# A change to a kernel

A Trainium2 kernel in raw Bass. Each change is traced through the code before it is run; then its result is given, and at the end why.

## The inputs

From the reference program:

~~~python
D_MODEL = 1024
BATCH = 1
SEQ = 1024
DEPTH = 1
ATT_HEADS = 16
ATT_KV_HEADS = 4
ATT_HEAD_DIM = 64
ATT_WINDOW = 128
ATT_BLOCK = 128
ROPE_THETA = 10000.0
MLSTM_HEADS = 4
MLSTM_V_DIM = D_MODEL // MLSTM_HEADS
MLSTM_QK_DIM = MLSTM_V_DIM // 2
MLSTM_CHUNK = 128
MLSTM_CONV = 4
D_FF = 2816
RMS_EPS = 1e-5
ATT_Q_W = ATT_HEADS * ATT_HEAD_DIM
ATT_KV_W = ATT_KV_HEADS * ATT_HEAD_DIM
ML_QK_W = MLSTM_HEADS * MLSTM_QK_DIM
ML_V_W = MLSTM_HEADS * MLSTM_V_DIM
SPLITS = (ATT_Q_W, ATT_KV_W, ATT_KV_W, ML_QK_W, ML_QK_W, ML_V_W, ML_V_W,
          MLSTM_HEADS, MLSTM_HEADS, D_MODEL, D_MODEL)
IN_PROJ_W = sum(SPLITS)
kernel_name = "hybrid_swa_sink_mlstm_macaron"
_drawn_inputs = setup_inputs
def setup_inputs(seed: int = 0) -> dict:
    key = jax.random.key(seed)
    ks = jax.random.split(key, 24)
    f32 = jnp.float32
    def nrm(k, shape, scale):
        return jax.random.normal(k, shape, f32) * scale
    def gain(k, shape):
        return 1.0 + 0.02 * jax.random.normal(k, shape, f32)
    L = DEPTH
    return {
        "x": jax.random.normal(ks[0], (BATCH, SEQ, D_MODEL), f32),
        "ffn1_norm": gain(ks[1], (L, D_MODEL)),
        "ffn1_w_gate": nrm(ks[2], (L, D_MODEL, D_FF), D_MODEL ** -0.5),
        "ffn1_w_up": nrm(ks[3], (L, D_MODEL, D_FF), D_MODEL ** -0.5),
        "ffn1_w_down": nrm(ks[4], (L, D_FF, D_MODEL), D_FF ** -0.5),
        "mix_norm": gain(ks[5], (L, D_MODEL)),
        "w_in": nrm(ks[6], (L, D_MODEL, IN_PROJ_W), D_MODEL ** -0.5),
        "b_i": nrm(ks[7], (L, MLSTM_HEADS), 0.1),
        "b_f": jnp.linspace(3.0, 6.0, MLSTM_HEADS, dtype=f32)[None, :] + nrm(ks[8], (L, MLSTM_HEADS), 0.1),
        "attn_sinks": nrm(ks[9], (L, ATT_HEADS), 1.0),
        "conv_w": nrm(ks[10], (L, MLSTM_CONV, 2 * ML_QK_W), MLSTM_CONV ** -0.5),
        "conv_b": nrm(ks[11], (L, 2 * ML_QK_W), 0.01),
        "head_norm": gain(ks[12], (L, ML_V_W)),
        "w_att": nrm(ks[13], (L, ATT_Q_W, D_MODEL), ATT_Q_W ** -0.5),
        "w_mlstm": nrm(ks[14], (L, ML_V_W, D_MODEL), ML_V_W ** -0.5),
        "w_out": nrm(ks[15], (L, D_MODEL, D_MODEL), D_MODEL ** -0.5),
        "ffn2_norm": gain(ks[16], (L, D_MODEL)),
        "ffn2_w_gate": nrm(ks[17], (L, D_MODEL, D_FF), D_MODEL ** -0.5),
        "ffn2_w_up": nrm(ks[18], (L, D_MODEL, D_FF), D_MODEL ** -0.5),
        "ffn2_w_down": nrm(ks[19], (L, D_FF, D_MODEL), D_FF ** -0.5),
        "final_norm": gain(ks[20], (D_MODEL,)),
    }
def setup_inputs(seed=0):
    import zlib
    import numpy as np
    out = dict(_drawn_inputs(seed))
    spreads = {}
    factors = {'ffn1_norm': 5.741,
     'mix_norm': 5.124,
     'b_i': 64.0,
     'attn_sinks': 64.0,
     'conv_b': 64.0,
     'head_norm': 176.139,
     'ffn2_norm': 27.091,
     'final_norm': 25.673}
    for name, (base, spread) in spreads.items():
        noise = np.random.default_rng([zlib.crc32(name.encode()), seed]).standard_normal(out[name].shape)
        drawn = base * np.exp(spread * noise) if base else spread * noise
        out[name] = __import__('jax').numpy.asarray(drawn.astype(out[name].dtype))
    for name, factor in factors.items():
        out[name] = (out[name] * factor).astype(out[name].dtype)
    return out
~~~

## The kernel

This version passes the check below. Parts that the changes do not touch are left out, as marked.

~~~python
from contextlib import ExitStack
import numpy as np
import concourse.bass as bass
from concourse import mybir
from concourse.alu_op_type import AluOpType as ALU
ACT = mybir.ActivationFunctionType
F32 = mybir.dt.float32
F32R = mybir.dt.float32r
P = 128
D = 1024
S = 1024
KT = D // P
HALF = 512
F = 2816
FT = F // P
PAIRS = FT // 2
EPS = 1e-5
FFN_UNITS = 3 * FT
C_GAIN = 0
C_EPS = 32
C_HN = 33
C_BI, C_BF = 41, 42
C_CONV = 43
N_COLS = C_CONV + 5 * 8
HEADS, KV_HEADS, HD = 16, 4, 64
GROUP = HEADS // KV_HEADS
MH = 4
DV = D // MH
DK = DV // 2
NA = DV + 1
NB = S // P
BIG = 1e30
N_ROPE, N_RAW, N_CONV = 10, 18, 8
Z_TILES = N_ROPE + N_RAW + N_CONV
PROJ_UNITS = 1 + Z_TILES
U_PROJ = FFN_UNITS
U_BLK = U_PROJ + PROJ_UNITS
U_MERGE = U_BLK + 2 * NB
U_FFN2 = U_MERGE + 3 * KT
M_PROJ = 2 * FT
M_BLK = M_PROJ + PROJ_UNITS
M_MERGE = M_BLK + 2 * NB
M_FFN2 = M_MERGE + 3 * KT
class Lin:
    def __init__(self, reg, m=1, a=0):
        self.reg, self.m, self.a = reg, m, a
    def __mul__(self, k):
        return Lin(self.reg, self.m * k, self.a * k)
    def __add__(self, k):
        return Lin(self.reg, self.m, self.a + k)
    __radd__ = __add__
    def __sub__(self, k):
        return self + -k
def val(v):
    return v.reg * v.m + v.a if isinstance(v, Lin) else v
def hybrid_layer(nc, w_stream, x_t, cols, ident_d, sinks, rope_cs, masks, mask_big, sel_head, sel_last,
                 out, zs, gs, att_s, mem_s, x_s):
    with ExitStack() as ctx:
        e = ctx.enter_context
        base = [(nc.sbuf_base + 31) // 32 * 32]
        def at(name, shape, dt, offset):
            return nc.alloc_sbuf_tensor_at(name, shape, dt, offset=offset)
        def sb(name, shape, dt):
            t = at(name, shape, dt, base[0])
            size = 4
            for n in shape[1:]:
                size *= n
            base[0] += (size + 31) // 32 * 32
            return t
# ... lines 70 to 78 left out
        rstd_b = sb("rstd_b", [P, S], F32)
# ... lines 80 to 83 left out
        col = sb("col", [P, N_COLS], F32)
# ... lines 85 to 90 left out
        ps = [e(nc.psum_tensor(f"ps{i}", [P, S], F32)) for i in range(4)]
        def sem(name):
            return e(nc.semaphore(name))
        s_const = sem("s_const")
        s_x = [sem(f"s_x{i}") for i in range(KT)]
        s_ones = sem("s_ones")
        s_w = [sem(f"s_w{i}") for i in range(2)]
        s_whi = sem("s_whi")
        s_wlo = sem("s_wlo")
        s_unit = sem("s_unit")
        s_gs = sem("s_gs")
        s_silu = sem("s_silu")
        s_us = sem("s_us")
        s_h = sem("s_h")
        s_hhi = sem("s_hhi")
        s_hlo = sem("s_hlo")
        s_down = sem("s_down")
        s_xadd = sem("s_xadd")
        s_ahi = sem("s_ahi")
        s_alo = sem("s_alo")
        s_sq = sem("s_sq")
        s_acc = sem("s_acc")
        s_ss = sem("s_ss")
        s_root = sem("s_root")
        s_nr = sem("s_nr")
        s_rc = sem("s_rc")
        s_rbc = sem("s_rbc")
        s_rb = sem("s_rb")
        s_out = sem("s_out")
        s_fin = sem("s_fin")
        def load_unit(sp, n, slot, first=False):
            if not first:
                sp.wait_ge(s_wlo, val(n - 1))
            sp.dma_start(w_raw[slot][:], w_stream[val(n)]).then_inc(s_w[slot], 16)
        def load_units(sp, start, count):
            with sp.Fori(0, count // 2) as reg:
                i = Lin(reg)
                for j in range(2):
                    load_unit(sp, i * 2 + (start + j), (start + j) % 2)
            if count % 2:
                load_unit(sp, start + count - 1, (start + count - 1) % 2)
        def split_hi(act, n, slot, done=None):
            act.wait_ge(s_w[slot], val((n - slot) * 8 + 16 if isinstance(n, int) else n * 8 + (16 - 8 * slot)))
            if done is not None:
                act.wait_ge(done[0], val(done[1]))
            nc.scalar.copy(w_hi[slot][:], w_raw[slot][:]).then_inc(s_whi, 1)
        def split_lo(dve, n, slot):
            dve.wait_ge(s_whi, val(n + 1))
            nc.vector.tensor_tensor(w_lo[slot][:], w_raw[slot][:], w_hi[slot][:].bitcast(F32),
                                    ALU.subtract).then_inc(s_wlo, 1)
        def products(pe, out_ps, slot, hi, lo, k_wait=None, ks=(0, KT)):
            for k in range(*ks):
                if k_wait is not None:
                    pe.wait_ge(k_wait[0], val(k_wait[1] + k + 1))
                w = slice(k * P, (k + 1) * P)
                for i, (wt, a) in enumerate(((w_hi, hi), (w_hi, lo), (w_lo, hi))):
                    for t in range(2):
                        mm = nc.tensor.matmul(out_ps[:, t * HALF:(t + 1) * HALF], wt[slot][:, w],
                                              a[:, k, t * HALF:(t + 1) * HALF],
                                              start=(k == 0 and i == 0), stop=(k == KT - 1 and i == 2))
            if ks[1] == KT:
                mm.then_inc(s_unit, 1)
        def pe_sums(pe, norm):
            pe.wait_ge(s_acc, KT * (norm + 1) - (norm == 3))
            for j in range(KT):
                mm = nc.tensor.matmul(ps[2][:, j:j + 1], sqacc[:, j * P:(j + 1) * P], ones[:],
                                      start=(j == 0), stop=(norm < 3), skip_group_check=True)
            if norm == 3:
                pe.wait_ge(s_sq, (KT - 1) * (norm + 1))
                for j in range(KT):
                    mm = nc.tensor.matmul(ps[2][:, j:j + 1], sq[(KT - 2) % 2][:, j * P:(j + 1) * P], ones[:],
                                          start=False, stop=True, skip_group_check=True)
            mm.then_inc(s_ss, 1)
        def pe_spread(pe, norm):
            pe.wait_ge(s_rc, val(norm + 1))
            for j in range(KT):
                mm = nc.tensor.matmul(ps[3][:, j * P:(j + 1) * P],
                                      rstd_c[:, j:j + 1].to_broadcast([P, P]), ident[:],
                                      start=(j % 4 == 0), stop=True, skip_group_check=True)
                if j == KT - 1 or (norm == 3 and j == KT // 2 - 1):
                    mm.then_inc(s_rbc, 1)
        def act_norm_tile(act, norm, d, hi, ready):
            act.wait_ge(ready[0], ready[1])
            if hi is not None:
                g = C_GAIN + norm * KT + d
                nc.scalar.activation(hi[:, d, :], x[:, d, :], ACT.Copy,
                                     scale=col[:, g:g + 1]).then_inc(s_ahi, 1)
            if d == 0:
                if norm > 0:
# ... lines 180 to 185 left out
        def act_root(act, norm):
            act.wait_ge(s_ss, val(norm + 1))
            nc.scalar.activation(root[:], ps[2][:, 0:KT], ACT.Sqrt, bias=col[:, C_EPS:C_EPS + 1],
                                 scale=1.0 / D).then_inc(s_root, 1)
        def act_stats(act, norm):
            act_root(act, norm)
            act.wait_ge(s_rbc, val(norm + 1))
            nc.scalar.copy(rstd_b[:], ps[3][:]).then_inc(s_rb, 1)
        def dve_norm_tile(dve, norm, d, hi, lo):
            g = C_GAIN + norm * KT + d
            dve.wait_ge(s_ahi, val(KT * norm + d + 1))
            nc.vector.scalar_tensor_tensor(lo[:, d, :], x[:, d, :], col[:, g:g + 1],
                                           hi[:, d, :].bitcast(F32), ALU.mult,
                                           ALU.subtract).then_inc(s_alo, 1)
        def dve_stats(dve, norm):
            dve.wait_ge(s_root, val(norm + 1))
            nc.vector.reciprocal(rstd_c[:], root[:]).then_inc(s_nr, 1)
            nc.vector.tensor_scalar(ssv[:], ps[2][:, 0:KT], 1.0 / D, EPS, ALU.mult, ALU.add).then_inc(s_nr, 1)
            dve.wait_ge(s_nr, 5 * norm + 2)
            nc.vector.tensor_tensor(ssv[:], ssv[:], rstd_c[:], ALU.mult).then_inc(s_nr, 1)
            dve.wait_ge(s_nr, 5 * norm + 3)
            nc.vector.tensor_tensor(ssv[:], ssv[:], rstd_c[:], ALU.mult).then_inc(s_nr, 1)
            dve.wait_ge(s_nr, 5 * norm + 4)
            nc.vector.tensor_scalar(ssv[:], ssv[:], -0.5, 1.5, ALU.mult, ALU.add).then_inc(s_nr, 1)
            dve.wait_ge(s_nr, 5 * norm + 5)
            nc.vector.tensor_tensor(rstd_c[:], rstd_c[:], ssv[:], ALU.mult).then_inc(s_rc, 1)
        def pool_norm(pool, norm):
            for d in range(1, KT - (norm == 3)):
                pool.wait_ge(s_sq, (KT - 1) * norm + d)
                pool.wait_ge(s_acc, KT * norm + d)
                nc.gpsimd.tensor_tensor(sqacc[:], sqacc[:], sq[(d - 1) % 2][:], ALU.add).then_inc(s_acc, 1)
        class Ffn:
            def __init__(self, index, unit0, m0, norm, act, hidden):
                self.unit0, self.m0, self.norm = unit0, m0, norm
                self.hi, self.lo = act
                self.h_hi, self.h_lo = hidden
                self.f0 = FT * index
                self.a0 = PAIRS * KT * index
            def slot(self, n):
                return (self.unit0 + n) % 2
        def pe_down(pe, o, n, slot, p, par, half, first=False):
            pe.wait_ge(s_wlo, val(n + 1))
            pe.wait_ge(s_hlo, val(p * 2 + (o.f0 + 2)))
            for dd in range(4):
                d_ps = ps[2 + dd % 2]
                if not (first and dd < 2):
                    pe.wait_ge(s_xadd, val(p * KT + (o.a0 + 4 * half + dd - 1)))
                for j in range(2):
                    w = slice(j * HALF + dd * P, j * HALF + (dd + 1) * P)
# ... lines 235 to 240 left out
        def pe_ffn(pe, o):
            for n in range(4):
# ... lines 243 to 247 left out
                if n == 3:
                    pe.wait_ge(s_rb, val(o.norm + 1))
                if n == 0:
                    products(pe, ps[0], o.slot(0), o.hi, o.lo, k_wait=(s_alo, KT * o.norm))
# ... lines 252 to 259 left out
            def pair(n, p, par, first=False):
                for j in range(2):
                    pe.wait_ge(s_wlo, val(n + (3 * j + 1)))
                    pe.wait_ge(s_gs, val(p * 2 + (o.f0 + j)))
                    products(pe, ps[0], o.slot(j), o.hi, o.lo)
                    pe.wait_ge(s_wlo, val(n + (3 * j + 2)))
                    pe.wait_ge(s_us, val(p * 2 + (o.f0 + j)))
                    products(pe, ps[1], o.slot(j + 1), o.hi, o.lo)
                    pe_down(pe, o, n + (3 * j + 2), o.slot(j), p - 1, 1 - par, j, first and j == 0)
# ... lines 269 to 276 left out
        def act_silu(act, o, f):
            act.wait_ge(s_gs, val(f + (o.f0 + 1)))
            nc.scalar.activation(t_a[:], t_a[:], ACT.Silu).then_inc(s_silu, 1)
        def act_hhi(act, o, f, hslot):
            act.wait_ge(s_h, val(f + (o.f0 + 1)))
            nc.scalar.copy(o.h_hi[:, hslot, :], t_b[:]).then_inc(s_hhi, 1)
        def act_ffn(act, o, tail):
            for n in range(4):
                split_hi(act, o.unit0 + n + 2, o.slot(n), (s_unit, o.m0 + n + 1))
                if n == 0:
                    act_stats(act, o.norm)
                if n % 2 == 0:
                    act_silu(act, o, n // 2)
                else:
                    act_hhi(act, o, n // 2, n // 2)
            def pair(n, p, par, last=False):
                for j in range(2):
                    f = p * 2 + j
                    split_hi(act, n + (3 * j + 2), o.slot(j), (s_unit, p * 4 + (o.m0 + 2 * j + 1)))
                    act_silu(act, o, f)
                    split_hi(act, n + (3 * j + 3), o.slot(j + 1), (s_unit, p * 4 + (o.m0 + 2 * j + 2)))
                    act_hhi(act, o, f, 2 * par + j)
                    if not (last and j == 1):
                        split_hi(act, n + (3 * j + 4), o.slot(j), (s_down, p * KT + (o.a0 + 4 * j - 4)))
            pair(o.unit0 + 4, 1, 1)
            pair(o.unit0 + 10, 2, 0)
            with act.Fori(0, (PAIRS - 3) // 2) as reg:
                i = Lin(reg)
                for j in range(2):
                    pair(i * 12 + (o.unit0 + 16 + 6 * j), i * 2 + (3 + j), 1 - j)
            tail(act)
        def dve_gs(dve, o, f, src, wait):
            if wait:
                dve.wait_ge(s_h, val(f + o.f0))
            nc.vector.tensor_tensor(t_a[:], src[:], rstd_b[:], ALU.mult).then_inc(s_gs, 1)
        def dve_us(dve, o, f, src, wait):
            if wait:
                dve.wait_ge(s_hlo, val(f + o.f0))
            nc.vector.tensor_tensor(t_b[:], src[:], rstd_b[:], ALU.mult).then_inc(s_us, 1)
        def dve_h(dve, o, f):
            dve.wait_ge(s_silu, val(f + (o.f0 + 1)))
            dve.wait_ge(s_us, val(f + (o.f0 + 1)))
            nc.vector.tensor_tensor(t_b[:], t_b[:], t_a[:], ALU.mult).then_inc(s_h, 1)
        def dve_hlo(dve, o, f, hslot):
            dve.wait_ge(s_hhi, val(f + (o.f0 + 1)))
            nc.vector.tensor_tensor(o.h_lo[:, hslot, :], t_b[:], o.h_hi[:, hslot, :].bitcast(F32),
                                    ALU.subtract).then_inc(s_hlo, 1)
        def dve_xadd(dve, o, p, d):
            dve.wait_ge(s_down, val(p * KT + (o.a0 + d + 1)))
            dve.wait_ge(s_xadd, val(p * KT + (o.a0 + d - 7) if not isinstance(p, int) or p else o.a0))
            nc.vector.scalar_tensor_tensor(x[:, d, :], ps[2 + d % 2][:], 0.5, x[:, d, :],
                                           ALU.mult, ALU.add).then_inc(s_xadd, 1)
        def dve_ffn(dve, o, tail):
            if o.norm == 2:
                dve.wait_ge(s_xfin, KT)
            for n in range(4):
                split_lo(dve, o.unit0 + n + 2, o.slot(n))
                if n == 0:
                    dve_stats(dve, o.norm)
                    dve.wait_ge(s_rb, val(o.norm + 1))
                if n % 2 == 0:
                    dve_gs(dve, o, n // 2, ps[n], n > 0)
                else:
                    dve_us(dve, o, n // 2, ps[n], n > 1)
                    dve_h(dve, o, n // 2)
                    dve_hlo(dve, o, n // 2, n // 2)
            def pair(n, p, par, last=False):
                for j in range(2):
                    f = p * 2 + j
                    split_lo(dve, n + (3 * j + 2), o.slot(j))
                    dve.wait_ge(s_unit, val(p * 4 + (o.m0 + 2 * j + 1)))
                    dve_gs(dve, o, f, ps[0], True)
                    split_lo(dve, n + (3 * j + 3), o.slot(j + 1))
                    dve.wait_ge(s_unit, val(p * 4 + (o.m0 + 2 * j + 2)))
                    dve_us(dve, o, f, ps[1], True)
                    dve_xadd(dve, o, p - 1, 4 * j)
                    dve_h(dve, o, f)
                    dve_xadd(dve, o, p - 1, 4 * j + 1)
                    dve_hlo(dve, o, f, 2 * par + j)
                    for dd in range(2, 4):
                        dve_xadd(dve, o, p - 1, 4 * j + dd)
                    split_lo(dve, n + (3 * j + 4), o.slot(j))
            pair(o.unit0 + 4, 1, 1)
            pair(o.unit0 + 10, 2, 0)
            with dve.Fori(0, (PAIRS - 3) // 2) as reg:
                i = Lin(reg)
                for j in range(2):
                    pair(i * 12 + (o.unit0 + 16 + 6 * j), i * 2 + (3 + j), 1 - j)
            tail(dve)
        def dve_ffn_tail(dve, o, hi, lo):
            p = PAIRS - 1
            for d in range(KT):
                dve_xadd(dve, o, p, d)
                if hi is not None:
                    if d > 0:
                        dve_norm_tile(dve, o.norm + 1, d - 1, hi, lo)
                    if d == 3 or d == 7:
                        split_lo(dve, o.unit0 + FFN_UNITS + d // 4, o.slot(d // 4))
            if hi is not None:
                dve_norm_tile(dve, o.norm + 1, KT - 1, hi, lo)
        def act_ffn_tail(act, o, hi):
            last = o.a0 + KT * (PAIRS - 1)
            for d in range(KT):
                act_norm_tile(act, o.norm + 1, d, hi, (s_xadd, last + d + 1))
                if hi is not None and (d == 3 or d == 7):
                    split_hi(act, o.unit0 + FFN_UNITS + d // 4, o.slot(d // 4), (s_down, last + d + 1))
        def region(start, end):
            top = [start]
            def take(name, shape, dt=F32):
                size = 4
                for n in shape[1:]:
                    size *= n
                t = at(name, shape, dt, top[0])
                top[0] += (size + 31) // 32 * 32
                assert top[0] <= end, (name, top[0] - end)
                return t
            return take
# ... lines 394 to 474 left out
        N_BCONST = 6
# ... lines 476 to 478 left out
            def units(first, count):
                with pe.Fori(0, count // 2) as reg:
                    i = Lin(reg, 2)
                    for j in range(2):
                        ee = i + (first + j)
                        pe.wait_ge(s_wlo, val(ee + (U_PROJ + 1)))
                        if first + j >= 2:
                            pe.wait_ge(s_z, val(ee - 1))
                        products(pe, ps[(first + j) % 2], (U_PROJ + first + j) % 2, ra_hi, ra_lo)
# ... lines 488 to 507 left out
        def act_rope(act, ee, par, first=False):
            act.wait_ge(s_z, val(ee + 1))
            if not first:
                act.wait_ge(s_y, val(ee - 1))
            for q in range(4):
                o = q ^ 1
                nc.scalar.copy(swapped[32 * q:32 * q + 32, :],
                               z[par][32 * o:32 * o + 32, 3:3 + S]).then_inc(s_swap, 1)
        def act_proj(act):
# ... lines 517 to 526 left out
            def raw(first, count):
                with act.Fori(0, count // 2) as reg:
                    for j in range(2):
                        ee = Lin(reg, 2, first + j)
                        split_hi(act, ee + (U_PROJ + 2), (first + j) % 2, (s_unit, ee + (M_PROJ + 1)))
            raw(11, 2)
            with act.Fori(0, N_CONV // 2) as reg:
                for j in range(2):
# ... lines 535 to 539 left out
                    else:
                        nc.scalar.activation(y[0][:], y[0][:], ACT.Silu).then_inc(s_csilu, 1)
                        act.wait_ge(s_csilu, val(Lin(reg, 1, 1)))
                        nc.scalar.activation(y[0][:], y[0][:], ACT.Copy,
                                             scale=float(DK) ** -0.5).then_inc(s_y, 1)
            raw(21, 2)
            act_rows1(act)
# ... lines 547 to 552 left out
        def act_rows1(act):
            act.wait_ge(s_row, 3)
            nc.scalar.activation(r_t[:], rz_f[:], ACT.Abs).then_inc(s_rowa, 1)
            act.wait_ge(s_rowa, 1)
            nc.scalar.activation(r_t[:], r_t[:], ACT.Exp, scale=-1.0).then_inc(s_rowa, 1)
            act.wait_ge(s_rowa, 2)
            nc.scalar.activation(r_t[:], r_t[:], ACT.Ln, bias=1.0).then_inc(s_rowa, 1)
        def act_rows2(act):
            for i, (q, scale) in enumerate(((32, 1.0), (64, 1.0), (96, -1.0))):
                act.wait_ge(s_row, 17)
                nc.scalar.activation(rows[q:q + MH, :], rows[q:q + MH, :], ACT.Exp,
                                     scale=scale).then_inc(s_rowa, 1)
        def dve_rows0(dve):
            dve.wait_ge(s_unit, M_PROJ + 1)
            nc.vector.tensor_tensor(rz_f[:], ps[0][32:32 + MH, :], rstd_b[32:32 + MH, :],
                                    ALU.mult).then_inc(s_row, 1)
            dve.wait_ge(s_row, 1)
            nc.vector.tensor_tensor(rz_i[:], ps[0][0:MH, :], rstd_b[0:MH, :], ALU.mult).then_inc(s_z, 1)
        def dve_rows1(dve):
            dve.wait_ge(s_z, 1)
            nc.vector.tensor_scalar(rz_i[:], rz_i[:], col[0:MH, C_BI:C_BI + 1], None,
                                    ALU.add).then_inc(s_row, 1)
            nc.vector.tensor_scalar(rz_f[:], rz_f[:], col[0:MH, C_BF:C_BF + 1], None,
                                    ALU.add).then_inc(s_row, 1)
            nc.vector.memset(rows[:], 0.0).then_inc(s_row, 1)
            nc.vector.memset(r_d[:], 1.0).then_inc(s_row, 1)
            dve.wait_ge(s_row, 5)
            d_starts = r_d[:].rearrange("h (c l) -> h c l", l=P)
            nc.vector.memset(d_starts[:, :, 0:1], 0.0).then_inc(s_row, 1)
            nc.vector.memset(r_mp[:], 0.0).then_inc(s_row, 1)
# ... lines 583 to 613 left out
        def dve_cols(dve):
            dve.wait_ge(s_rt, 1)
            nc.vector.tensor_copy(cb_all[:, :, 0:4, :],
                                  ps[2][:].rearrange("p (c k l) -> p c k l", c=NB, k=4)[:, :, :, 0:MH]
                                  ).then_inc(s_cb, 1)
        def dve_z(dve, ee, par):
            dve.wait_ge(s_unit, val(ee + (M_PROJ + 1)))
            nc.vector.tensor_tensor(z[par][:, 3:3 + S], ps[par][:], rstd_b[:], ALU.mult).then_inc(s_z, 1)
        def y_free(dve, ee, slot, peeled):
            if not peeled:
                dve.wait_ge(s_st[slot], val(ee * 8 + (-8 if slot else -16)))
        def dve_proj(dve):
            split_lo(dve, U_PROJ + 2, U_PROJ % 2)
            dve_stats(dve, 1)
            dve.wait_ge(s_rb, 2)
            dve_rows0(dve)
            nc.vector.memset(z[0][:, 0:3], 0.0).then_inc(s_pad, 1)
# ... lines 631 to 644 left out
            def raw(ee, par):
                split_lo(dve, ee + (U_PROJ + 2), par)
                dve.wait_ge(s_unit, val(ee + (M_PROJ + 1)))
                y_free(dve, ee, par, False)
                nc.vector.tensor_tensor(y[par][:], ps[par][:], rstd_b[:], ALU.mult).then_inc(s_z, 1)
            rope(1, 1, True)
            rope(2, 0, True)
# ... lines 652 to 679 left out
            def raws(first, count):
                with dve.Fori(0, count // 2) as reg:
                    for j in range(2):
                        raw(Lin(reg, 2, first + j), (1 + j) % 2)
# ... lines 684 to 694 left out
            def store(ee, par, ready):
                sp.wait_ge(ready[0], val(ready[1]))
                sp.dma_start(zs[val(ee - 1)], y[par][:]).then_inc(s_st[par], 16)
            def tick(ee, k, ready):
                load_unit(sp, ee + (U_PROJ + 2), k % 2)
                store(ee - 1, 1 - k % 2, ready)
# ... lines 701 to 735 left out
        def lin(n, k, c):
            return n * k + c
        def pcol(g):
            return (g % 2) * HALF + (g // 2) * 2 * P
        def pe_htt(pe, n):
            pe.wait_ge(b["hn"], val(n))
            for t in range(KT):
                mm = nc.tensor.transpose(ps[3][:, t * P:(t + 1) * P], hn[:, t * P:(t + 1) * P], ident[:])
            mm.then_inc(b["htt"], 1)
        def pe_block(pe, n, first=False):
            def scores(j):
                for g in range(GROUP):
                    o = ps[1 + j % 2][:, pcol(g):pcol(g) + 2 * P]
                    nc.tensor.matmul(o, q_hl[:, GROUP * j + g, :], k_hi[:, j, :], start=True, stop=False,
                                     skip_group_check=True)
                    mm = nc.tensor.matmul(o, q_hl[0:HD, GROUP * j + g, :], k_lo[0:HD, j, :], start=False,
                                          stop=True, skip_group_check=True)
                mm.then_inc(b["s"], 1)
            def turn_p(j):
                pe.wait_ge(b["pn"], val(lin(n, 4, j + 1)))
                for t in range(1, 2 * GROUP, 2) if first else range(2 * GROUP):
                    mm = nc.tensor.transpose(ps[1 + j % 2][:, t * P:(t + 1) * P],
                                             sm[j % 2][:, t * P:(t + 1) * P], ident[:])
                mm.then_inc(b["pt"], 1)
            def weigh_v(j):
                pe.wait_ge(b["pte"], val(lin(n, 4, j + 1)))
                if j >= 2:
                    pe.wait_ge(b["on"], val(lin(n, 8, 2 * j - 2)))
                o = ps[3][:, (1 - j % 2) * HALF:(2 - j % 2) * HALF]
                p_t = ptb[j % 2][:].rearrange("p (g k q) -> p g k q", g=GROUP, k=2)
                for k in ((1,) if first else (0, 1)):
                    mm = nc.tensor.matmul(o.rearrange("p (g q) -> p g q", g=GROUP), vnat[:, k, j, :, :],
                                          p_t[:, :, k, :], start=(first or k == 0), stop=(k == 1))
                mm.then_inc(b["pv"], 1)
            def gate(c, k0, k1):
                if k0 == 0:
                    pe.wait_ge(s_wlo, val(lin(n, 2, U_BLK + c + 1)))
                products(pe, ps[0], (U_BLK + c) % 2, ra_hi, ra_lo, ks=(k0, k1))
# ... lines 774 to 843 left out
        def act_keys(act, n):
            if not isinstance(n, int) or n:
                act.wait_ge(b["s"], val(lin(n, 4, 0)))
            act.wait_ge(b["zql"], val(lin(n, 128, 128)))
            nc.scalar.copy(k_hi[:, :, 0:P], k_hi[:, :, P:2 * P]).then_inc(b["kp"], 1)
            nc.scalar.copy(q_hl[:], zq[:]).then_inc(b["kh"], 1)
            act.wait_ge(b["kp"], val(lin(n, 1, 1)))
            nc.scalar.copy(k_hi[:, :, P:2 * P], zk[:]).then_inc(b["kh"], 1)
        def dve_keys(dve, n):
            dve.wait_ge(b["kh"], val(lin(n, 2, 2)))
            nc.vector.tensor_tensor(q_hl[HD:P, :, :], zq[HD:P, :, :], q_hl[HD:P, :, :].bitcast(F32),
                                    ALU.subtract).then_inc(b["ql"], 1)
            nc.vector.tensor_copy(k_lo[0:HD, :, 0:P], k_lo[0:HD, :, P:2 * P].bitcast(F32)).then_inc(b["klp"], 1)
            dve.wait_ge(b["klp"], val(lin(n, 1, 1)))
            nc.vector.tensor_tensor(k_lo[0:HD, :, P:2 * P], zk[0:HD], k_hi[0:HD, :, P:2 * P].bitcast(F32),
                                    ALU.subtract).then_inc(b["ql"], 1)
        def pool_hn(pool, n):
            pool.wait_ge(b["lv"], val(lin(n, 2, 0)))
            nc.gpsimd.tensor_tensor(yy[:], y0[:], y0[:], ALU.mult).then_inc(b["ns"], 1)
            pool.wait_ge(b["ns"], val(lin(n, 5, -4)))
            pool.wait_ge(b["dd"], val(lin(n, 5, 0)))
            nc.gpsimd.tensor_tensor(yy[:], yy[:], half_var[:], ALU.mult).then_inc(b["ns"], 1)
            pool.wait_ge(b["ns"], val(lin(n, 5, -3)))
            nc.gpsimd.tensor_tensor(yy[:], yy[:], three_halves[:], ALU.add).then_inc(b["ns"], 1)
            pool.wait_ge(b["ns"], val(lin(n, 5, -2)))
            nc.gpsimd.tensor_tensor(yc[:], yy[:], y0[:], ALU.mult).then_inc(b["ns"], 1)
            pool.wait_ge(b["ns"], val(lin(n, 5, -1)))
            nc.gpsimd.tensor_tensor(scl[:], yc[:], rn[:], ALU.mult).then_inc(b["ns"], 1)
            pool.wait_ge(b["ns"], val(lin(n, 5, 0)))
            nc.gpsimd.tensor_tensor(hn[:].rearrange("p (h v) -> p h v", h=MH), nd[:, :, 0:DV],
                                    scl[:].unsqueeze(2).to_broadcast([P, MH, DV]),
                                    ALU.mult).then_inc(b["hn"], 1)
        def act_hte(act, n):
            act.wait_ge(b["htt"], val(n))
            if not isinstance(n, int) or n > 1:
                act.wait_ge(b["hts"], val(lin(n, 16, -16)))
            nc.scalar.copy(ht[:], ps[3][:]).then_inc(b["hte"], 1)
        def act_att_hi(act, k):
            act.wait_ge(s_ld[k % 4], 16 * (k // 4 + 1))
            act.wait_ge(s_unit, M_MERGE)
            nc.scalar.copy(ra_hi[:, k, :], att_stage[k % 4][:]).then_inc(s_fhi, 1)
        def dve_att_lo(dve, k):
            dve.wait_ge(s_fhi, k + 1)
            nc.vector.tensor_tensor(ra_lo[:, k, :], att_stage[k % 4][:], ra_hi[:, k, :].bitcast(F32),
                                    ALU.subtract).then_inc(s_flo, 1)
        def load_att(sp, k):
            if k >= 4:
                sp.wait_ge(s_flo, k - 3)
            sp.dma_start(att_stage[k % 4][:], att_s[k, :, P:]).then_inc(s_ld[k % 4], 16)
        def act_block(act, n, first=False, last=False):
            def exps(j):
                act.wait_ge(b["nm"], val(lin(n, 4, j + 1)))
                for g in range(GROUP):
                    h = GROUP * j + g
                    p = sm[j % 2][:, pcol(g):pcol(g) + 2 * P]
                    nc.scalar.activation(p, p, ACT.Exp, bias=nm[:, h:h + 1], scale=HD ** -0.5,
                                         accum_out=rs[:, h:h + 1]).then_inc(b["p"], 1)
                act.wait_ge(b["sn"], val(lin(n, 4, j + 1)))
                q = slice(GROUP * j, GROUP * (j + 1))
                nc.scalar.activation(es[:, q], sn[:, q], ACT.Exp).then_inc(b["p"], 1)
            def take_p(j):
                act.wait_ge(b["pt"], val(lin(n, 4, j + 1)))
                if j >= 2:
                    act.wait_ge(b["pv"], val(lin(n, 4, j - 1)))
                nc.scalar.copy(ptb[j % 2][:], ps[1 + j % 2][:]).then_inc(b["pte"], 1)
            exps(0)
            exps(1)
            if not first:
                act_hte(act, n)
            take_p(0)
            if not first:
                split_hi(act, lin(n, 2, U_BLK + 1), (U_BLK + 1) % 2, (s_unit, lin(n, 2, M_BLK)))
            take_p(1)
            exps(2)
            exps(3)
            take_p(2)
            split_hi(act, lin(n, 2, U_BLK + 2), U_BLK % 2, (s_unit, lin(n, 2, M_BLK + 1)))
            take_p(3)
            act.wait_ge(b["vmt"], val(lin(n, 1, 1)))
            nc.scalar.copy(vmn[:, :, 0:DV], ps[0][:].rearrange("p (h v) -> p h v", h=MH)).then_inc(b["vme"], 1)
            act.wait_ge(b["dm"], val(lin(n, 1, 1)))
            for h in range(MH):
                q = slice(h * P, (h + 1) * P)
                nc.scalar.activation(dt_[:, q], dm[:, q], ACT.Exp, bias=cb[:, 0, h:h + 1],
                                     scale=-1.0).then_inc(b["dx"], 1)
            if not last:
                act_keys(act, n + 1)
            for h in range(MH):
                act.wait_ge(b["n2"], val(lin(n, 4, h + 1)))
                if h >= 2:
                    act.wait_ge(b["nd"], val(lin(n, 4, h - 1)))
                nc.scalar.activation(tmp[h % 2][:, 0:NA], ps[2][:, (h % 2) * HALF:(h % 2) * HALF + NA],
                                     ACT.Copy, scale=cb[:, 2, h:h + 1]).then_inc(b["tmp"], 1)
            act.wait_ge(b["dd"], val(lin(n, 5, 3)))
            for h in range(MH):
                nc.scalar.activation(hn[:, h * DV:(h + 1) * DV], nd[:, h, 0:DV], ACT.Square,
                                     scale=rn[:, h:h + 1], accum_out=ssq[:, h:h + 1]).then_inc(b["ssq"], 1)
            if last:
                for k in range(4):
                    act_att_hi(act, k)
            act.wait_ge(b["dd"], val(lin(n, 5, 4)))
            nc.scalar.activation(lv[:], var[:], ACT.Ln).then_inc(b["lv"], 1)
            act.wait_ge(b["lv"], val(lin(n, 2, 1)))
            nc.scalar.activation(y0[:], lv[:], ACT.Exp, scale=-0.5).then_inc(b["lv"], 1)
        def dve_block(dve, n, first=False, last=False):
            def maxima(j):
# ... lines 950 to 962 left out
            def divisors(j):
                q = slice(GROUP * j, GROUP * (j + 1))
                dve.wait_ge(b["p"], val(lin(n, 20, 5 * j + 5)))
                nc.vector.tensor_tensor(rd[:, q], rs[:, q], es[:, q], ALU.add).then_inc(b["den"], 1)
                dve.wait_ge(b["den"], val(lin(n, 4, j + 1)))
                nc.vector.reciprocal(rd[:, q], rd[:, q]).then_inc(b["rd"], 1)
                dve.wait_ge(b["rd"], val(lin(n, 4, j + 1)))
                p = sm[j % 2][:].rearrange("p (a b k) -> p a b k", a=2, b=2)
                nc.vector.tensor_tensor(p, p, rd[:, q].rearrange("p (b a) -> p a b", a=2).unsqueeze(3)
                                        .to_broadcast([P, 2, 2, 2 * P]), ALU.mult).then_inc(b["pn"], 1)
# ... lines 973 to 1002 left out
            if not first:
                dve.wait_ge(s_gst[0], val(lin(n, 16, 0)))
            nc.vector.tensor_tensor(t_a[:], ps[0][:], rstd_b[:], ALU.mult).then_inc(b["gz"], 1)
            if not first:
                split_lo(dve, lin(n, 2, U_BLK + 1), (U_BLK + 1) % 2)
# ... lines 1008 to 1021 left out
            dve.wait_ge(b["dx"], val(lin(n, 4, 4)))
            nc.vector.tensor_tensor(ptm[:], ps[1][:, HALF:2 * HALF], dt_[:], ALU.mult).then_inc(b["ptm"], 1)
            if not last:
                dve_keys(dve, n + 1)
# ... lines 1026 to 1048 left out
            if not first:
                dve.wait_ge(s_gst[1], val(lin(n, 16, 0)))
            nc.vector.tensor_tensor(t_b[:], ps[0][:], rstd_b[:], ALU.mult).then_inc(b["gz"], 1)
        def load_za(sp, n):
            for dst, t0, t1 in ((zq, 0, 8), (zk, 8, 10)):
                for half in range(2):
                    for odd in range(2):
                        sp.dma_start(dst[HD * half:HD * (half + 1), odd::2, :],
                                     zs[t0:t1, HD * odd:HD * (odd + 1), bass.ds(val(lin(n, P, 0)), P)]
                                     .rearrange("t p c -> p t c")).then_inc(b["zql"], 16)
        def load_zv(sp, n):
            sp.dma_start(zv[:], zs[10:12, :, bass.ds(val(lin(n, P, 0)), P)].rearrange("t p c -> p t c")
                         ).then_inc(b["zvl"], 16)
        def load_zm(sp, n):
            sp.wait_ge(s_st[0], 16 * (Z_TILES // 2))
            for i, t in enumerate((N_ROPE + 10, N_ROPE + 2)):
                sp.dma_start(zm[:, 8 * i:8 * i + 8, :],
                             zs[t:t + 8, :, bass.ds(val(lin(n, P, 0)), P)].rearrange("t p c -> p t c")
                             ).then_inc(b["zml"], 16)
        def store_ht(sp, n):
            sp.wait_ge(b["hte"], val(n))
            sp.dma_start(mem_s[:, :, bass.ds(val(n * P), P)].rearrange("t p c -> p t c"),
                         ht[:].rearrange("p (t l) -> p t l", t=KT)).then_inc(b["hts"], 16)
        def sp_block(sp, n, first=False, last=False):
# ... lines 1073 to 1086 left out
            if last:
                sp.wait_ge(b["ots"], 16 * NB)
                for k in range(4):
                    load_att(sp, k)
            else:
                sp.wait_ge(b["n2"], val(lin(n, 4, 4)))
                load_zm(sp, n + 1)
            sp.wait_ge(b["gz"], val(lin(n, 2, 2)))
            sp.dma_start(gs[val(lin(n, 2, 1))], t_b[:]).then_inc(s_gst[1], 16)
        def sp_blocks(sp):
            for i in range(2):
                sp.wait_ge(s_st[i], 16 * (Z_TILES // 2))
            load_zm(sp, 0)
            sp_block(sp, 0, first=True)
            with sp.Fori(1, NB - 1) as reg:
                sp_block(sp, Lin(reg))
            sp_block(sp, NB - 1, last=True)
            for k in range(4, KT):
                load_att(sp, k)
        def pe_blocks(pe):
            pe.wait_ge(s_z, PROJ_UNITS - 1)
            pe.wait_ge(s_sos, 1)
            pe_block(pe, 0, first=True)
            with pe.Fori(1, NB) as reg:
                pe_block(pe, Lin(reg))
        def act_blocks(act):
            act_block(act, 0, first=True)
            with act.Fori(1, NB - 1) as reg:
                act_block(act, Lin(reg))
            act_block(act, NB - 1, last=True)
        def dve_block_init(dve):
            dve.wait_ge(s_bconst, 16 * N_BCONST)
            nc.vector.memset(k_hi[:].bitcast(F32), 0.0).then_inc(b["init"], 1)
            nc.vector.memset(k_lo[:].bitcast(F32), 0.0).then_inc(b["init"], 1)
            nc.vector.memset(vnat[:], 0.0).then_inc(b["init"], 1)
            nc.vector.memset(cst[:], 0.0).then_inc(b["init"], 1)
            nc.vector.tensor_scalar(sink8[:], sinkc[:], HD ** 0.5, None, ALU.mult).then_inc(b["init"], 1)
        def dve_blocks(dve):
            nc.vector.memset(vmn[:, :, DV:DV + 1], 1.0).then_inc(b["init"], 1)
            nc.vector.memset(three_halves[:], 1.5).then_inc(b["init"], 1)
            dve.wait_ge(b["init"], 7)
            dve.wait_ge(s_sos, 1)
            dve_block(dve, 0, first=True)
            with dve.Fori(1, NB - 1) as reg:
                dve_block(dve, Lin(reg))
            dve_block(dve, NB - 1, last=True)
        s_sg = sem("s_sg")
        s_sgo = sem("s_sgo")
        s_ym = sem("s_ym")
        s_ysum = sem("s_ysum")
        s_mem = sem("s_mem")
        s_xfin = sem("s_xfin")
        s_lg = [sem(f"s_lg{i}") for i in range(2)]
        s_lo = [sem(f"s_lo{i}") for i in range(2)]
        s_lm = [sem(f"s_lm{i}") for i in range(2)]
# ... lines 1142 to 1146 left out
        def pe_merge(pe):
            for part, (hi, lo) in enumerate(((ra_hi, ra_lo), (rb_hi, rb_lo), (ra_hi, ra_lo))):
                def unit(c, k_wait=None, ks=(0, KT)):
# ... lines 1150 to 1152 left out
                    if part == 0:
                        if isinstance(c, int):
                            if c == 0:
                                pe.wait_ge(b["gz"], 2 * NB)
                            else:
                                pe.wait_ge(b["nd"], MH * NB)
                        else:
                            pe.wait_ge(s_ym, val(c - 1))
# ... lines 1161 to 1168 left out
                if part == 0:
                    pe.wait_ge(b["c"], 4 * NB)
                    pe_htt(pe, NB)
                unit(1)
# ... lines 1173 to 1175 left out
        def act_merge(act):
            for k in range(4, KT):
                act_att_hi(act, k)
            split_hi(act, U_MERGE + 1, w_slot[1], (s_unit, M_MERGE))
            act_hte(act, NB)
            def branch(part):
                with act.Fori(0, KT // 2) as reg:
                    for j in range(2):
                        c = Lin(reg, 2, j)
                        gate = gate_stage[part][j][:]
                        act.wait_ge(s_lg[j], val(Lin(reg, 16, 16 + 16 * KT // 2 * part)))
                        nc.scalar.activation(gate, gate, ACT.Sigmoid).then_inc(s_sg, 1)
                        split_hi(act, c + (U_MERGE + KT * part + 2), w_slot[j],
                                 (s_unit, c + (M_MERGE + KT * part + 1)))
                        if part == 0:
                            act.wait_ge(s_lo[j], val(Lin(reg, 16, 16)))
                            nc.scalar.activation(o_stage[j][:], o_stage[j][:], ACT.Sigmoid).then_inc(s_sgo, 1)
                            act.wait_ge(s_mem, val(c + 1))
                            nc.scalar.copy(rb_hi[:, bass.ds(val(c), 1), :].rearrange("p o s -> p (o s)"),
                                           mem_stage[j][:]).then_inc(s_fhi, 1)
                        else:
                            act.wait_ge(s_ysum, val(c + 1))
                            nc.scalar.copy(ra_hi[:, bass.ds(val(c), 1), :].rearrange("p o s -> p (o s)"),
                                           x[:, bass.ds(val(c), 1), :].rearrange("p o s -> p (o s)")
                                           ).then_inc(s_fhi, 1)
            branch(0)
            branch(1)
            for c in range(KT):
                split_hi(act, U_MERGE + 2 * KT + c + 2, w_slot[c % 2], (s_unit, M_MERGE + 2 * KT + c + 1))
                act_norm_tile(act, 2, c, rb_hi, (s_xfin, c + 1))
# ... lines 1206 to 1209 left out
            def tile_of(t, c):
                return t[:, bass.ds(val(c), 1), :].rearrange("p o s -> p (o s)")
# ... lines 1212 to 1245 left out
        def sp_merge(sp):
            for i in range(2):
                sp.wait_ge(s_gst[i], 16 * NB)
            def load_gate(c, j, part):
                sp.dma_start(gate_stage[part][j][:], gs[val(c * 2 + part)]).then_inc(s_lg[j], 16)
            def load_mem(c, j):
                sp.dma_start(o_stage[j][:], zs[val(c + (N_ROPE + 18))]).then_inc(s_lo[j], 16)
                sp.dma_start(mem_stage[j][:], mem_s[val(c), :, P:]).then_inc(s_lm[j], 16)
# ... lines 1254 to 1256 left out
            store_ht(sp, NB)
            sp.wait_ge(b["hts"], 16 * NB)
            for c in range(2):
                load_mem(c, c)
# ... lines 1261 to 1277 left out
                    load_unit(sp, c + (U_MERGE + KT + 2), w_slot[j])
            sp.wait_ge(s_flo, 2 * KT)
            for c in range(KT):
                if c:
                    sp.wait_ge(s_xfin, c)
                sp.dma_start(t_b[:], x_s[:, c, :]).then_inc(s_lx, 16)
                load_unit(sp, U_MERGE + 2 * KT + c + 2, w_slot[c % 2])
        ffn1 = Ffn(0, 0, 0, 0, (ra_hi, ra_lo), (rb_hi, rb_lo))
        ffn2 = Ffn(1, U_FFN2, M_FFN2, 2, (rb_hi, rb_lo), (ra_hi, ra_lo))
        block = e(nc.Block())
        @block.sync
        def _(sp):
            sp.dma_start(x[:, 0, :], x_t[:, 0, :]).then_inc(s_x[0], 16)
            sp.dma_start(col[:], cols).then_inc(s_const, 16)
            sp.dma_start(ident[:], ident_d).then_inc(s_const, 16)
            for i in range(1, KT):
                if i in (1, 3):
                    load_unit(sp, i // 2, i // 2, first=True)
                sp.dma_start(x[:, i, :], x_t[:, i, :]).then_inc(s_x[i], 16)
            load_units(sp, 2, FFN_UNITS)
            sp_proj(sp)
            sp_blocks(sp)
            sp_merge(sp)
            load_units(sp, U_FFN2 + 2, FFN_UNITS - 2)
            for half in range(2):
                c = slice(half * HALF, (half + 1) * HALF)
                for d in range(0, KT, 2):
                    sp.wait_ge(s_fin, half * KT + d + 2)
                    sp.dma_start(out[:, d:d + 2, c], x[:, d:d + 2, c]).then_inc(s_out, 16)
            sp.wait_ge(s_out, 16 * KT)
        @block.tensor
        def _(pe):
            pe.wait_ge(s_const, 32)
            pe.wait_ge(s_ones, 1)
            pe_ffn(pe, ffn1)
            pe_proj(pe)
            pe_blocks(pe)
            pe_merge(pe)
            pe_ffn(pe, ffn2)
            pe_sums(pe, 3)
            pe_spread(pe, 3)
        @block.scalar
        def _(act):
            act.wait_ge(s_const, 32)
            for d in range(KT):
                act_norm_tile(act, 0, d, ra_hi, (s_x[d], 16))
                if d % 2 == 0 and d < 4:
                    split_hi(act, d // 2, d // 2)
            act_ffn(act, ffn1, lambda act: act_ffn_tail(act, ffn1, ra_hi))
            act_proj(act)
            act_blocks(act)
            act_merge(act)
            act_ffn(act, ffn2, lambda act: act_ffn_tail(act, ffn2, None))
            act_root(act, 3)
        @block.vector
        def _(dve):
            nc.vector.memset(ones[:], 1.0).then_inc(s_ones, 1)
            dve.wait_ge(s_const, 32)
            for d in range(KT):
                dve_norm_tile(dve, 0, d, ra_hi, ra_lo)
                if d % 2 == 0 and d < 4:
                    split_lo(dve, d // 2, d // 2)
            dve_ffn(dve, ffn1, lambda dve: dve_ffn_tail(dve, ffn1, ra_hi, ra_lo))
            dve_proj(dve)
            dve_blocks(dve)
            dve_merge(dve)
            dve_ffn(dve, ffn2, lambda dve: dve_ffn_tail(dve, ffn2, None, None))
            dve_stats(dve, 3)
            for half in range(2):
                dve.wait_ge(s_rbc, 4 + half)
                c = slice(half * HALF, (half + 1) * HALF)
                for d in range(KT):
                    g = C_GAIN + 3 * KT + d
                    nc.vector.scalar_tensor_tensor(x[:, d, c], x[:, d, c], col[:, g:g + 1], ps[3][:, c],
                                                   ALU.mult, ALU.mult).then_inc(s_fin, 1)
        @block.gpsimd
        def _(pool):
            pool_norm(pool, 0)
            pool_norm(pool, 1)
            pool.wait_ge(b["init"], 7)
            with pool.Fori(1, NB + 1) as reg:
                pool_hn(pool, Lin(reg))
            pool_norm(pool, 2)
            pool_norm(pool, 3)
def tile_weights(w):
    return w.reshape(KT, P, w.shape[1] // P, P).transpose(2, 1, 0, 3).reshape(-1, P, D)
def tile_down(w):
    return w.reshape(PAIRS, 2, P, 2, HALF).transpose(0, 3, 2, 1, 4).reshape(-1, P, D)
def ffn_stream(gate, up, down):
    g, u, d = tile_weights(gate), tile_weights(up), tile_down(down)
    parts = [g[0:1], u[0:1], g[1:2], u[1:2]]
    for p in range(1, PAIRS):
        for j in range(2):
            f, h = 2 * p + j, 2 * (p - 1) + j
            parts += [g[f:f + 1], u[f:f + 1], d[h:h + 1]]
    return parts + [d[-2:]]
def projection_columns(a):
    w = a["w_in"][0]
    at = np.cumsum([0, D, 256, 256, 512, 512, D, D, MH, MH, D, D])
    q, k, v, qm, km, vm, om, i, f, ga, gm = [w[:, at[n]:at[n + 1]] for n in range(11)]
    gates = np.zeros((D, P), w.dtype)
    gates[:, 0:MH], gates[:, 32:32 + MH] = i, f
    turns = [t[:, c * P:(c + 1) * P] for c in range(MH) for t in (qm, km)]
    ends = [t[:, c * P:(c + 1) * P] for c in range(KT) for t in (ga, gm)]
    return np.concatenate([gates, q, k, v] + turns + [vm, om] + ends, axis=1)
def kernel(**inputs):
    import concourse.bacc as bacc
    from concourse.bass_utils import run_bass_kernel_spmd
    a = {k: np.asarray(v) for k, v in inputs.items()}
    w_stream = np.concatenate(
        ffn_stream(a["ffn1_w_gate"][0], a["ffn1_w_up"][0], a["ffn1_w_down"][0])
        + [tile_weights(projection_columns(a))]
# ... lines 1390 to 1392 left out
    def by_tile(v):
        return v.reshape(KT, P).T
    def on_heads(v):
        return np.concatenate([v, np.zeros(P - MH, v.dtype)])[:, None]
# ... lines 1397 to 1405 left out
    rope_cs = np.stack([np.tile(cos, (4, 1)), np.tile(np.concatenate([-sin, sin]), (2, 1))]).astype(np.float32)
# ... lines 1407 to 1423 left out
    args = [nc.dram_tensor(k, v.shape, F32, kind="ExternalInput").ap() for k, v in arrays.items()]
    args.append(nc.dram_tensor("out_t", (P, KT, S), F32, kind="ExternalOutput").ap())
    for name, shape in (("zs", (Z_TILES, P, S)), ("gs", (2 * KT, P, S)), ("att_s", (KT, P, P + S)),
                        ("mem_s", (KT, P, P + S)), ("x_s", (P, KT, S))):
        args.append(nc.dram_tensor(name, shape, F32, kind="Internal").ap())
# ... lines 1429 to 1433 left out
~~~

## The check

Each version is built for the chip and then run in the instruction-level simulator with its race detector on. The run must end, and the outputs must be finite and agree with the reference within bounds. A version can fail by a data race, a semaphore race, a deadlock, NaN or inf, wrong values, a read of memory that it has not written, or a refusal by the build. The simulator fills memory that was never written with NaN and refuses most reads of bytes that still belong to an earlier tile.

## Change 1, to the kernel above

~~~diff
--- before.py
+++ after.py
@@ -118,6 +118,8 @@
         s_rb = sem("s_rb")
         s_out = sem("s_out")
         s_fin = sem("s_fin")
+        s_gain = sem("s_gain")
+        s_fin_pool = sem("s_fin_pool")
         def load_unit(sp, n, slot, first=False):
             if not first:
                 sp.wait_ge(s_wlo, val(n - 1))
@@ -323,7 +325,9 @@
                                     ALU.subtract).then_inc(s_hlo, 1)
         def dve_xadd(dve, o, p, d):
             dve.wait_ge(s_down, val(p * KT + (o.a0 + d + 1)))
-            dve.wait_ge(s_xadd, val(p * KT + (o.a0 + d - 7) if not isinstance(p, int) or p else o.a0))
+            before = p * KT + (o.a0 + d - 7) if not isinstance(p, int) or p else o.a0
+            if not isinstance(before, int) or before > 0:
+                dve.wait_ge(s_xadd, val(before))
             nc.vector.scalar_tensor_tensor(x[:, d, :], ps[2 + d % 2][:], 0.5, x[:, d, :],
                                            ALU.mult, ALU.add).then_inc(s_xadd, 1)
         def dve_ffn(dve, o, tail):
@@ -1111,7 +1115,8 @@
                 pe_block(pe, Lin(reg))
         def act_blocks(act):
             act_block(act, 0, first=True)
-            with act.Fori(1, NB - 1) as reg:
+            act_block(act, 1)
+            with act.Fori(2, NB - 1) as reg:
                 act_block(act, Lin(reg))
             act_block(act, NB - 1, last=True)
         def dve_block_init(dve):
@@ -1302,7 +1307,10 @@
             for half in range(2):
                 c = slice(half * HALF, (half + 1) * HALF)
                 for d in range(0, KT, 2):
-                    sp.wait_ge(s_fin, half * KT + d + 2)
+                    if d < KT - 2:
+                        sp.wait_ge(s_fin, half * (KT - 2) + d + 2)
+                    else:
+                        sp.wait_ge(s_fin_pool, 2 * half + 2)
                     sp.dma_start(out[:, d:d + 2, c], x[:, d:d + 2, c]).then_inc(s_out, 16)
             sp.wait_ge(s_out, 16 * KT)
         @block.tensor
@@ -1329,6 +1337,13 @@
             act_merge(act)
             act_ffn(act, ffn2, lambda act: act_ffn_tail(act, ffn2, None))
             act_root(act, 3)
+            for d in range(KT - 2, KT):
+                g = C_GAIN + 3 * KT + d
+                nc.scalar.activation(x[:, d, :], x[:, d, :], ACT.Copy, scale=col[:, g:g + 1]).then_inc(s_gain, 1)
+            for half in range(2):
+                c = slice(half * HALF, (half + 1) * HALF)
+                act.wait_ge(s_rbc, 4 + half)
+                nc.scalar.copy(rstd_b[:, c], ps[3][:, c]).then_inc(s_rb, 1)
         @block.vector
         def _(dve):
             nc.vector.memset(ones[:], 1.0).then_inc(s_ones, 1)
@@ -1346,7 +1361,7 @@
             for half in range(2):
                 dve.wait_ge(s_rbc, 4 + half)
                 c = slice(half * HALF, (half + 1) * HALF)
-                for d in range(KT):
+                for d in range(KT - 2):
                     g = C_GAIN + 3 * KT + d
                     nc.vector.scalar_tensor_tensor(x[:, d, c], x[:, d, c], col[:, g:g + 1], ps[3][:, c],
                                                    ALU.mult, ALU.mult).then_inc(s_fin, 1)
@@ -1359,6 +1374,12 @@
                 pool_hn(pool, Lin(reg))
             pool_norm(pool, 2)
             pool_norm(pool, 3)
+            for half in range(2):
+                c = slice(half * HALF, (half + 1) * HALF)
+                for d in range(KT - 2, KT):
+                    pool.wait_ge(s_rb, 4 + half)
+                    pool.wait_ge(s_gain, d - (KT - 3))
+                    nc.gpsimd.tensor_tensor(x[:, d, c], x[:, d, c], rstd_b[:, c], ALU.mult).then_inc(s_fin_pool, 1)
 def tile_weights(w):
     return w.reshape(KT, P, w.shape[1] // P, P).transpose(2, 1, 0, 3).reshape(-1, P, D)
 def tile_down(w):
~~~

### Trace

1. The diff, in order.
 - New semaphores `s_gain` and `s_fin_pool`.
 - `dve_xadd`: the wait on `s_xadd` is issued only when its value is a `Lin` or above 0.
 - `act_blocks`: block 1 is peeled, and the loop becomes `Fori(2, NB - 1)`.
 - Sync output loop: tiles 0 to 5 wait on `s_fin` with new counts; tiles 6 and 7 wait on `s_fin_pool`.
 - Scalar tail: tiles 6 and 7 of `x` are scaled by the gain in place (`s_gain`), then each half of `ps[3]` is copied into `rstd_b` (`s_rb`).
 - Vector tail: the loop shrinks from 8 tiles to `KT - 2` = 6.
 - GpSimd tail: four products `x * rstd_b` increment `s_fin_pool`.

2. `dve_xadd`. For ffn1, `o.a0` = 0. With p = 0, `before` = 0 and the wait goes; a wait for at least 0 orders nothing. For p = 1, d = 0, `before` = 8 + 0 - 7 = 1, so it stays. For ffn2, `a0` = 11 * 8 = 88, so p = 0 gives 88 and it stays. In the loop p is a `Lin`, so the expression is a `Lin` and the wait stays. At the tail p = 10, d = 7, `before` = 80 + 7 - 7 = 80 for ffn1, also kept. No ordering is lost.

3. `act_blocks`. Does `act_block(act, 1)` with an integer issue the same waits as the first loop trip did? `split_hi` picks `(n - slot) * 8 + 16` for an integer and `n * 8 + (16 - 8 * slot)` for a `Lin`; these are equal. `act_hte(act, 1)` waits for `htt` 1 and skips `hts`, whose old value was 16 - 16 = 0. `act_keys(act, 2)` waits for `s` 8 and `zql` 384, the values that the `Lin` gave. The loop then runs 2 to 6, and block 7 follows: eight blocks as before. `first` and `last` keep their defaults in block 1. The hidden parts of `act_block` are none, so this closes.

4. Sync counts. The vector loop now gives 6 increments per half. In half 0 the waits are 2, 4, 6; in half 1 they are 6 + 2 = 8, 10, 12, matching the total of 12. GpSimd gives 2 per half, waited for as 2 and 4. Eight output DMAs still raise `s_out` by 128 = `16 * KT`. Each pair of tiles is stored only after its own products.

5. Gain scaling. Can `x[:, 6, :]` be overwritten while something still reads it? The final residual adds are seen by Scalar through `(s_xadd, last + d + 1)` in `act_ffn_tail`. The squares are counted by `s_sq`; `pe_sums` waits for `(KT - 1) * 4` = 28, then raises `s_ss`, and `act_root` waits for 4. That wait precedes the new activations, so the squares, their sums and the residual adds are finished. `act_norm_tile` is partly left out, but `hi` is `None` for norm 3, and the printed gain read of `x` is therefore absent. Vector now touches only tiles 0 to 5. `col` was loaded under `s_const`. A Copy activation with a column scale is a form already used in `act_norm_tile`. The scaling in place closes.

6. `rstd_b`. Its earlier readers in ffn2 are `dve_gs` and `dve_us`, all before the last residual adds on Vector, which Scalar has waited for. `s_rb` receives 1 for each of norms 0, 1 and 2, so the two new copies bring it to 4 and 5. GpSimd waits for 4 and 5, so it reads the half just written. It also waits for `s_gain` 6 - 5 = 1 and 7 - 5 = 2, so tile 6 waits for its own scaling and tile 7 for the second. All three operands are fp32 in SBUF; no PSUM operand reaches GpSimd. The four products touch separate pieces of `x` and need no order among themselves.

7. `s_rbc`. Norms 0 to 2 raise it to 3; in norm 3 `pe_spread` raises it after j = 3 and after j = 7, to 4 and 5. Half 0 of `ps[3]` is 512 fp32, one 2 KiB bank; half 1 is the next. The tensor engine may write bank 1 while half 0 is read, in another bank. So writes against reads are ordered.

8. Who reads `ps[3][:, c]` now? Vector: after `dve.wait_ge(s_rbc, 4 + half)`, six `scalar_tensor_tensor` with `ps[3][:, c]` as second tensor. Scalar: after `act.wait_ge(s_rbc, 4 + half)`, `nc.scalar.copy(rstd_b[:, c], ps[3][:, c])`. Is there an order between the two? Scalar has no wait on `s_fin`. Vector has no wait on `s_rb` in this tail; `dve_stats` ends on `s_nr`. Both are released by the same increment. All 128 partitions and the same 512 columns are read by both.

9. Could timing keep them apart? Scalar's two gain activations over 1024 columns depend on `s_ss`, while Vector's path needs `dve_stats` and then `pe_spread`. Per the Trainium skill's ScalarE page, each takes about 186 to 280 ns plus 0.833 ns per element, so roughly 1.1 us, two together about 2.2 us. Vector needs six small operations and the matmuls, so Scalar may arrive before or shortly after the first release. Vector then spends six operations of 512 elements on bank 0, several hundred ns each. Even a late Scalar copy lands inside that stretch. In half 1 the copy can also fall beside Vector's reads. No line separates them.

10. Are two reads a conflict? In ordinary memory they are not, and both would return the same finite values. For PSUM the Trainium skill's PSUM page states that any two engines on one bank and quadrant at once raise a collision, ScalarE reads with VectorE reads included, and that colliding reads can return wrong data. The version before had Vector as the only reader here. In `dve_stats` the shared read of `ps[2]` comes after `s_root`, so that pair is ordered.

11. Remaining places. The name `s_rb` gains a GpSimd waiter, with a single incrementing engine, so its waits are unambiguous. `s_gain` and `s_fin_pool` each have one incrementing engine. No cycle appears: Scalar needs Tensor, Tensor needs Vector's `s_rc`, and GpSimd needs Scalar only.

12. Weighing. Counts, loops, buffer reuse and operand rules close. The one open place is the unordered read of each `ps[3]` bank by Scalar and Vector, released by the same `s_rbc` value. If the check's detector counts only pairs with a write, the version would pass, since the arithmetic is equivalent. By the bank rule it is a conflict that nothing prevents, so the forecast is a PSUM bank conflict at the first half of the final norm, with real doubt over reads against reads.

Verdict before the run: it fails with a data race (chance of passing: 45 in 100).

### Result

The version failed with a data race.

~~~text
PsumBankConflict: PSUM bank conflict (core 0): Activation READ(ps3) and the earlier DVE READ(ps3) both use PSUM bank 6, partitions 0-31, and nothing orders them: the earlier instruction is DVE instruction #1511 and engine Activation is only synchronized with DVE instructions through #1505.
Prior Instruction I-8955 : DVE TensorScalarPtr out=[dt.float32@x_49_set+5120:[[8192, 128], [1, 512]]] in=[dt.float32@x_49_set+5120:[[8192, 128], [1, 512]], dt.float32@col_65_set+29:[[83, 128], [1, 1]], dt.float32@ps3_set:[[1024, 128], [1, 512]]] op0=AluOpType.mult reverse0=False op1=AluOpType.mult reverse1=False apply_transpose=False is_tensor_scalar_addr=False is_scalar_tensor_tensor=True is_tensor_tensor_scan=False negate_second_output=False  update:S[s_fin]++1
Current Instruction I-7004 : ACT TensorCopy wait:S[s_rbc]>=4 out=[dt.float32@rstd_b_60_set:[[1024, 128], [1, 512]]] in=[dt.float32@ps3_set:[[1024, 128], [1, 512]]]  update:S[s_rb]++1
~~~

## Trying a fix

Step 8 found it: bank 6 is the first half of `ps[3]`, I-7004 is Scalar's new copy released by `s_rbc` at 4, I-8955 one of Vector's six reads. Vector must wait for that copy in each half; this order also lets GpSimd start before `s_fin` moves.

~~~diff
--- before.py
+++ after.py
@@ -1361,4 +1361,5 @@
             for half in range(2):
                 dve.wait_ge(s_rbc, 4 + half)
+                dve.wait_ge(s_rb, 4 + half)
                 c = slice(half * HALF, (half + 1) * HALF)
                 for d in range(KT - 2):
~~~

Norms 0 to 2 leave `s_rb` at 3, and the two copies raise it to 4 and 5, so each group of Vector reads now follows Scalar's read of the same bank. Scalar's second copy may overlap Vector's first group, but uses bank 7 against bank 6. Scalar needs only `s_rbc`, raised without Vector's final products, so no cycle forms. The remaining risk is a later fault in the GpSimd products or stores, whose counts close. Chance of passing: 93 in 100.

The patched version passed the check.

The pass confirms that ordering each Scalar copy of `ps[3][:, c]` before Vector's reads of that bank closes the fault; it was not run on a chip. The patch cures the fault; Vector's final products now also wait for what Scalar issues ahead of each copy, the two gain activations included. That norms 0 to 2 leave `s_rb` at exactly 3 rests partly on left-out lines, since the increment for norm 1 is not printed; the printed waits for `s_rb` at 2 in `dve_proj` and at 3 in `dve_ffn` for ffn2 agree with it. The kept `s_rbc` wait is now implied by `s_rb`. Making Scalar's copies wait for `s_fin` 6 and 12 would serve instead; no run tested that.

## Why change 1 failed

The rule that decides the case comes from the Trainium skill's PSUM page: two different engines may not use one PSUM bank and quadrant at once, read against read included. Before the change Vector was the sole reader of `ps[3]` in the final norm, so a wait on Tensor alone was enough. By that page, overlapping reads on a chip raise `PSUM_COLLISION` and mostly return wrong data, so harm is real if they overlap.

The trace in hindsight. Steps 8 and 10 decided it and hold. The result settles the doubt in step 12 over "reads against reads": the checker reports such a pair. Step 9's overlap in time is an estimate that the message neither proves nor needs, since it reports missing order. Step 5 rested partly on `act_norm_tile`, whose lines are partly left out; the patched version keeps the gain scaling unchanged and passes.

To carry over. When a change makes another engine use a PSUM bank, look for waits that order its accesses against every other engine's accesses to the same bank and quadrant, reads against reads included; a common wait on the producer orders neither reader against the other.
